# A change to a kernel

A Trainium2 kernel in raw Bass. Each change is traced through the code before it is run; then its result is given, and at the end why.

## The inputs

From the reference program:

~~~python
D_MODEL = 1024
BATCH = 1
SEQ = 256
DEPTH = 2
N_MIXERS = 2
D_FF = 2816
NORM_EPS = 1e-6
N_NORMS = 6
MACARON_WEIGHT = 0.5
GLA_HEADS = 4
GLA_DK = D_MODEL // 2
GLA_DV = D_MODEL
GLA_HK = GLA_DK // GLA_HEADS
GLA_HV = GLA_DV // GLA_HEADS
GLA_RANK = 16
GLA_GATE_NORMALIZER = 16.0
GLA_CHUNK = 64
GLA_IN = 2 * GLA_DK + 2 * GLA_DV + GLA_RANK
SSD_EXPAND = 2
SSD_DI = SSD_EXPAND * D_MODEL
SSD_HEADDIM = 64
SSD_HEADS = SSD_DI // SSD_HEADDIM
SSD_STATE = 128
SSD_GROUPS = 8
SSD_HPG = SSD_HEADS // SSD_GROUPS
SSD_CONV = 4
SSD_CHUNK = 64
SSD_CONV_DIM = SSD_DI + 2 * SSD_GROUPS * SSD_STATE
SSD_IN = SSD_DI + SSD_CONV_DIM + SSD_HEADS
kernel_name = 'hybrid_gla_ssd_macaron_sandwich'
_drawn_inputs = setup_inputs
def setup_inputs(seed: int = 0) -> dict:
    key = jax.random.key(seed)
    ks = jax.random.split(key, 20)
    f32 = jnp.float32
    n_gla = (DEPTH + 1) // 2
    n_ssd = DEPTH // 2
    def nrm(k, shape, scale):
        return jax.random.normal(k, shape, f32) * scale
    x = nrm(ks[0], (BATCH, SEQ, D_MODEL), 1.0)
    ffn_w_gate = nrm(ks[1], (DEPTH, 2, D_MODEL, D_FF), D_MODEL ** -0.5)
    ffn_w_up = nrm(ks[2], (DEPTH, 2, D_MODEL, D_FF), D_MODEL ** -0.5)
    ffn_w_down = nrm(ks[3], (DEPTH, 2, D_FF, D_MODEL), D_FF ** -0.5)
    norm_gain = 1.0 + nrm(ks[4], (DEPTH, N_NORMS, D_MODEL), 0.05)
    gla_w_in = nrm(ks[5], (n_gla, D_MODEL, GLA_IN), D_MODEL ** -0.5)
    gla_w_gk2 = nrm(ks[6], (n_gla, GLA_RANK, GLA_DK), GLA_RANK ** -0.5)
    gla_b_gk = nrm(ks[7], (n_gla, GLA_DK), 0.1)
    gla_norm = 1.0 + nrm(ks[8], (n_gla, GLA_DV), 0.05)
    gla_w_out = nrm(ks[9], (n_gla, GLA_DV, D_MODEL), GLA_DV ** -0.5)
    ssd_w_in = nrm(ks[10], (n_ssd, D_MODEL, SSD_IN), D_MODEL ** -0.5)
    ssd_conv_w = nrm(ks[11], (n_ssd, SSD_CONV, SSD_CONV_DIM), SSD_CONV ** -0.5)
    ssd_conv_b = nrm(ks[12], (n_ssd, SSD_CONV_DIM), 0.05)
    dt0 = jnp.exp(jax.random.uniform(ks[13], (n_ssd, SSD_HEADS), f32, math.log(1e-3), math.log(0.1)))
    ssd_dt_bias = dt0 + jnp.log(-jnp.expm1(-dt0))
    ssd_A_log = jnp.log(jax.random.uniform(ks[14], (n_ssd, SSD_HEADS), f32, 1.0, 16.0))
    ssd_D = 1.0 + nrm(ks[15], (n_ssd, SSD_HEADS), 0.1)
    ssd_norm = 1.0 + nrm(ks[16], (n_ssd, SSD_DI), 0.05)
    ssd_w_out = nrm(ks[17], (n_ssd, SSD_DI, D_MODEL), SSD_DI ** -0.5)
    return {'x': x, 'ffn_w_gate': ffn_w_gate, 'ffn_w_up': ffn_w_up, 'ffn_w_down': ffn_w_down,
            'norm_gain': norm_gain, 'gla_w_in': gla_w_in, 'gla_w_gk2': gla_w_gk2, 'gla_b_gk': gla_b_gk,
            'gla_norm': gla_norm, 'gla_w_out': gla_w_out, 'ssd_w_in': ssd_w_in, 'ssd_conv_w': ssd_conv_w,
            'ssd_conv_b': ssd_conv_b, 'ssd_dt_bias': ssd_dt_bias, 'ssd_A_log': ssd_A_log, 'ssd_D': ssd_D,
            'ssd_norm': ssd_norm, 'ssd_w_out': ssd_w_out}
def setup_inputs(seed=0):
    import zlib
    import numpy as np
    out = dict(_drawn_inputs(seed))
    spreads = {}
    factors = {}
    for name, (base, spread) in spreads.items():
        noise = np.random.default_rng([zlib.crc32(name.encode()), seed]).standard_normal(out[name].shape)
        drawn = base * np.exp(spread * noise) if base else spread * noise
        out[name] = __import__('jax').numpy.asarray(drawn.astype(out[name].dtype))
    for name, factor in factors.items():
        out[name] = (out[name] * factor).astype(out[name].dtype)
    return out
~~~

## The kernel

This version passes the check below. Parts that the changes do not touch are left out, as marked.

~~~python
import itertools
from contextlib import ExitStack
import concourse.bass as bass
from concourse import mybir
ALU = mybir.AluOpType
ACT = mybir.ActivationFunctionType
F32 = mybir.dt.float32
F32R = mybir.dt.float32r
P = 128
T = 256
NT = T // P
D = 1024
KD = D // P
D_FF = 2816
UW = 256
UNIT = KD * UW
# ... lines 17 to 26 left out
CONV = 4
NEVER = -1.0e30
SLOT_P1, SLOT_P2, SLOT_P3, SLOT_O = 0, 1, 2, 3
# ... lines 30 to 87 left out
        self.eng, self.sem, self.base, self.k = eng, sem, 0, 0
# ... lines 89 to 97 left out
        self.before = self.base + self.k
# ... lines 99 to 102 left out
def trunk(nc, x, ffn_w_gate, ffn_w_up, ffn_w_down, norm_gain, gla_w_in, gla_w_gk2, gla_b_gk,
          gla_norm, gla_w_out, ssd_w_in, ssd_conv_w, ssd_conv_b, ssd_dt_bias, ssd_A_log, ssd_D,
          ssd_norm, ssd_w_out, out):
    with ExitStack() as ctx:
        def sb(name, shape, dt=F32):
            return ctx.enter_context(nc.sbuf_tensor(name, shape, dt))
        def sem(name):
            return ctx.enter_context(nc.semaphore(name))
        raw = sb("raw", [P, 4, UNIT])
        ws = sb("ws", [P, 4, 2, UNIT], F32R)
        xres = sb("xres", [P, NT, D])
        xT = sb("xT", [P, KD, 2, T], F32R)
        hT = sb("hT", [P, 2, 2, 2, T], F32R)
        exps = sb("exps", [P, SSD_G * GROUP_COLS])
        scr = sb("scr", [P, 2, 2048])
        gpost = sb("gpost", [P, D])
        gcol = sb("gcol", [P, 12 * KD])
        feat = sb("feat", [P, 4, CONV - 1 + T])
        ca = sb("ca", [P, 4, T])
# ... lines 122 to 126 left out
        zf = sb("zf", [P, NT, 256])
# ... lines 128 to 136 left out
        pcol = sb("pcol", [P, 2, P])
        r_wide = vs[:, 0, :]
        sums, low_sums = fm, ca
# ... lines 140 to 145 stand in the diff
        wgk = xdt[0:GLA_RANK, :, :].rearrange("p t n -> p (t n)")
        lrT = dx[0:GLA_RANK, 0, :]
        dtT = xw[0:SSD_H, 0, :]
        csT = dx[0:SSD_H, 0, :]
        cs_rows = nc.dram_tensor("cs_rows", (SSD_H, T), F32, kind="Internal").ap()
# ... lines 151 to 155 left out
        ps = ctx.enter_context(nc.psum_tensor("ps", [P, 8, 512], F32))
        grow = zf[0:12 * KD, 0, 0:P]
        JUNK = scr[:, 1, 0:D]
# ... lines 159 to 162 left out
        SP, E0, ROOT, ROOTP, ME0, MH, RPOST, TMP, MHP, RPRE, TMPP = (
# ... lines 164 to 169 left out
        A, B, C, E = 4, 5, 6, 7
# ... lines 171 to 173 left out
        lo_done = [sem(f"lo_done{s}") for s in range(4)]
        tile_mm = [sem(f"tile_mm{s}") for s in range(4)]
# ... lines 176 to 203 left out
        p1_out, p2_out, p3_out = sem("p1_out"), sem("p2_out"), sem("p3_out")
# ... lines 205 to 207 left out
        upd_mm, state_done = sem("upd_mm"), sem("state_done")
        in_mm, off_mm = sem("in_mm"), sem("off_mm")
        y_done, y_sq, y_out, yn_done = sem("y_done"), sem("y_sq"), sem("y_out"), sem("yn_done")
# ... lines 211 to 216 stand in the diff
        block = ctx.enter_context(nc.Block())
        @block.sync
        def _(sp):
            def at(value):
                return value if isinstance(value, int) else sp.snap(value)
            def cols(w, col, n=UW):
                return w.rearrange("(k p) n -> p k n", p=P)[:, :, bass.ds(col, n)]
            def load_cols(slot, w, col, count):
                dst = raw[:, slot, :].rearrange("p (k n) -> p k n", k=KD)
                src = cols(w, at(col))
                if count is not None:
                    sp.wait_ge(lo_done[slot], count)
# ... lines 229 to 231 left out
            def load_two(slot, w, col0, col1, count):
                dst = raw[:, slot, :].rearrange("p (k c n) -> p k c n", k=KD, c=2)
                starts = at(col0), at(col1)
                if count is not None:
                    sp.wait_ge(lo_done[slot], count)
                for c, col in enumerate(starts):
                    sp.dma_start(dst[:, :, c, :], cols(w, col, P)).then_inc(loaded[slot], 16)
            def load_rows(slot, w, row, count):
                dst = raw[:, slot, :].rearrange("p (j n) -> p j n", j=2)
                starts = at(row), at(row + P)
                if count is not None:
                    sp.wait_ge(lo_done[slot], count)
# ... lines 244 to 255 left out
            def load_first(ph, slot):
# ... lines 257 to 259 left out
                if kind == "ffn":
                    wg, wu = ffn_w_gate[layer, which], ffn_w_up[layer, which]
                    for s in range(2):
                        if used_before(ph, s):
                            sp.wait_ge(lo_done[s], used_before(ph, s))
# ... lines 265 to 476 left out
        def _(act):
            def hi(slot, count):
                act.wait_ge(loaded[slot], (count + 1) * 32)
                if not (isinstance(count, int) and count == 0):
                    act.wait_ge(tile_mm[slot], count * 2)
                act.activation(ws[:, slot, 0, :], raw[:, slot, :], ACT.Copy).then_inc(hi_done[slot], 1)
            def hi_last(n, n0):
                act.wait_ge(loaded[SLOT_P3], (n + n0[SLOT_P3]) * 32)
                act.wait_ge(tile_mm[SLOT_P1], (n + n0[SLOT_P1]) * 2)
                act.activation(ws[:, SLOT_P1, 0, :], raw[:, SLOT_P3, :], ACT.Copy).then_inc(hi_done[SLOT_P3], 1)
            def hi_out_last(n, n0):
                act.wait_ge(loaded[SLOT_P3], (n + 1 + n0[SLOT_P3]) * 32)
                act.wait_ge(tile_mm[SLOT_P3], (n - 1 + n0[SLOT_P3]) * 2)
                act.activation(ws[:, SLOT_P3, 0, :], raw[:, SLOT_P3, :], ACT.Copy).then_inc(hi_done[SLOT_P3], 1)
            def tiles_out(slot, count, banks, outs, done, scales=(1.0, 1.0)):
# ... lines 492 to 497 stand in the diff
                else:
                    act.wait_ge(tile_mm[SLOT_P3], 2 * used_before(b, SLOT_P3) - 1 + t)
                act.activation(JUNK[:, n * 512:(n + 1) * 512], ps[:, 2 * t + n, :], ACT.Square,
# ... lines 501 to 531 left out
            def x_high(b, t, ks):
                for k in ks:
                    act.wait_ge(xnT, 8 * b + 4 * t + k // 2 + 1)
                    act.activation(xT[:, k, 0, t * P:(t + 1) * P], ps[:, A + k // 2, (k % 2) * P:(k % 2 + 1) * P],
                                   ACT.Copy, scale=gcol[:, 16 * b + k:16 * b + k + 1]).then_inc(xT_hi, 1)
            def gate_up_hi(unit, q, first=None):
# ... lines 538 to 545 left out
                if first is not None:
                    for s in range(2):
                        if used_before(first, s):
                            act.wait_ge(tile_mm[s], 2 * used_before(first, s))
                c = slice(q * QW, (q + 1) * QW)
                act.activation(ws[:, 0:2, 0, c], raw[:, 0:2, c], ACT.Copy).then_inc(gu_hi, 1)
            def gate(unit, t, bank):
                act.wait_ge(gu_mm, unit * 2 + t + 1)
                act.activation(fm[:, t, :], ps[:, bank + t, 0:UW], ACT.Silu, scale=RPRE[t]).then_inc(silu_g, 1)
            def hT_high(edge, t, bank):
                act.wait_ge(hT_mm, edge * 2 + t + 1)
                act.activation(hT[:, 0, :, 0, t * P:(t + 1) * P], ps[:, bank + t, 0:T].rearrange("p (j n) -> p j n", j=2),
                               ACT.Copy).then_inc(h_hi, 1)
            def low_out(unit, s):
                act.wait_ge(gu_mm, unit * 2 + s + 1)
                act.activation(low_sums[:, 2 * s:2 * s + 2, :], ps[:, A + 2 * s:A + 2 * s + 2, T:2 * T],
                               ACT.Copy).then_inc(low_copied, 1)
# ... lines 563 to 565 left out
            def hT_high_wide(n, par):
                act.wait_ge(h_full, n + 1)
                act.activation(hT[:, par, :, 0, :], sums[:, 2:4, :], ACT.Copy).then_inc(h_hi, 2)
            def boundary(b):
# ... lines 570 to 573 left out
                if b == 0:
                    act.wait_ge(gains_T, 1)
                    act.activation(gcol[:, :], ps[:, 3, 0:12 * KD], ACT.Copy).then_inc(gains_done, 1)
# ... lines 577 to 626 left out
            def ffn(ph):
                units, hiddens, inner = gate_units_before(ph), hidden_before(ph), inner_before(ph)
                n0 = first_use(ph)
                if ph + 1 < NPH and not unscaled(ph + 1):
                    act.wait_ge(params_in, 16 * 11)
                    act.wait_ge(small_mm, 1)
                    act.activation(sw[:, :, 0, 0:SSD_H], dtw[:, :, :], ACT.Copy).then_inc(small_hi, 1)
# ... lines 634 to 686 left out
            def gla_start(ph, n0):
                unit = gate_units_before(ph)
                def pair_out(t):
                    act.wait_ge(gu_mm, unit * 2 + t + 1)
                    act.wait_ge(r_done, NT * ph + t + 1)
                    act.activation(zf[:, t, :], ps[:, t, 0:UW], ACT.Copy, scale=RPRE[t]).then_inc(p2_out, 1)
                    act.wait_ge(r_squared, 1)
                    act.activation(vs[:, t, :], ps[:, t, UW:2 * UW], ACT.Copy, scale=R2[:, t:t + 1]).then_inc(p3_out, 1)
# ... lines 695 to 697 left out
                act.activation(lrT, ps[0:GLA_RANK, C, 0:T], ACT.Copy).then_inc(small_out, 1)
# ... lines 699 to 727 left out
            def ssd_start(ph, n0):
                unit = gate_units_before(ph)
                def pair_out(t):
                    act.wait_ge(gu_mm, unit * 2 + t + 1)
                    act.activation(zf[:, t, :], ps[:, t, 0:UW], ACT.Copy).then_inc(p3_out, 1)
                    act.activation(zn[:, t, :], ps[:, t, UW:2 * UW], ACT.Copy).then_inc(zn_out, 1)
                def feature_out(slot, count, c, out, done):
                    act.wait_ge(tile_mm[slot], count * 2 + c + 1)
                    act.activation(out, ps[:, A + c, 0:T], ACT.Copy).then_inc(done, 1)
                act.wait_ge(small_mm, 2)
                act.activation(dtT, ps[0:SSD_H, 2, 0:T], ACT.Copy).then_inc(small_out, 1)
# ... lines 739 to 747 left out
                act.activation(csT, ps[0:SSD_H, E, 0:T], ACT.Copy).then_inc(cs_copied, 1)
# ... lines 749 to 759 left out
                for c in range(4):
                    act.wait_ge(conv_step, 16 if c > 1 else 8)
                    tile = c if c < 2 else 8 * c
                    act.activation(fm[:, c, :], ca[:, c, :], ACT.Silu, bias=pcol[:, 1, tile:tile + 1]).then_inc(feat_done, 1)
            def mixer(ph, kind, n):
# ... lines 765 to 768 left out
                def body(g, proj, scan, outp):
# ... lines 770 to 775 left out
                    def gate_silu():
# ... lines 777 to 781 left out
                        act.wait_ge(p3_out if ssd else p2_out, 2 * (g - 1 + G) + 2)
                        act.activation(zs[:, :, :], zf[:, :, :], ACT.Silu).then_inc(zs_done, 1)
# ... lines 784 to 794 left out
                    def p3_tile(o, t, bank):
                        act.wait_ge(tile_mm[SLOT_P3], (o + n0[SLOT_P3]) * 2 + t + 1)
                        act.activation((zf if ssd else vs)[:, t, :], ps[:, bank, 0:T], ACT.Copy,
# ... lines 798 to 802 left out
                                           bias=EPS_COL[1.0 / 16]).then_inc(root_y, 1)
                    second = ssd and isinstance(g, int) and g == 2
                    if scan and not tail and not (ssd and first) and not second:
                        gate_silu()
# ... lines 807 to 814 stand in the diff
                        for j in range(2):
                            act.activation(hT[:, par, j, 0, :], ps[:, bank if scan or j == 0 else B, j * T:(j + 1) * T], ACT.Copy,
                                           scale=pcol[:, 1, bass.ds(2 * g + (gain0 - 4 + j), 1)]).then_inc(yT_hi, 1)
                    if outp and (proj or not scan) and not second:
                        transposed(C)
                    def rows_out():
                        act.wait_ge(tok_T, g - 1 + G + 1)
                        act.wait_ge(tok_mul, 4 * (g - 1))
                        act.activation(xtok[:, :, :].rearrange("p t n -> p (t n)"), ps[:, E, :], ACT.Copy).then_inc(tok_out, 1)
                    if scan and not second and not (tail and ssd):
                        act.wait_ge(tok_T, g - 1 + G + 1)
                        if ssd:
                            if not first:
                                act.wait_ge(tok_mul, 4 * (g - 1))
                            act.activation(xtok[:, :, :].rearrange("p t n -> p (t n)"), ps[:, E, :],
                                           ACT.Copy).then_inc(tok_out, 1)
                        else:
                            act.activation(xw[:, 0, 0:P], ps[:, E, 0:P], ACT.Copy).then_inc(tok_out, 1)
                    if second:
                        gate_silu()
                    if proj and not (first and ssd):
                        if first:
                            act.wait_ge(zs_done, 1)
                        elif ahead:
                            hi_last(n, n0)
                        else:
                            hi(SLOT_P3, g + n0[SLOT_P3])
                        if second:
                            transposed(C)
                            rows_out()
# ... lines 845 to 853 stand in the diff
                    if first and ssd:
                        hi(SLOT_P1, g + n0[SLOT_P1] + 1)
                        gate_silu()
                        act.wait_ge(zs_done, G + 1)
                        act.activation(zf[:, :, :], zn[:, :, :], ACT.Copy).then_inc(p3_out, 2)
                        decays(g)
                        tiles_out(SLOT_P2, g + n0[SLOT_P2], 0, [feat[:, 2 + c, CONV - 1:] for c in range(2)], p2_out)
                        act.wait_ge(y_done, g)
                        squares()
                        hi(SLOT_P2, g + n0[SLOT_P2] + 1)
# ... lines 864 to 866 left out
                    if ahead and not ssd:
                        act.wait_ge(p2_out, 2 * (g + G) + 2)
                        act.activation(xtok, zf[:, :, :], ACT.Silu).then_inc(zs_done, 1)
# ... lines 870 to 900 left out
                    if ahead and ssd:
                        act.wait_ge(tok_T, g + G + 1)
                        act.wait_ge(tok_mul, 4 * g)
                        act.activation(xtok[:, :, :].rearrange("p t n -> p (t n)"), ps[:, E, :], ACT.Copy).then_inc(tok_out, 1)
# ... lines 905 to 940 left out
        def _(dve):
            step = Links(dve, dve_step)
            def lo(slot, count):
                dve.wait_ge(hi_done[slot], count + 1)
                low_part(slot, slice(0, UNIT)).then_inc(lo_done[slot], 1)
            def lo_last(count):
                dve.wait_ge(hi_done[SLOT_P3], count + 1)
                dve.tensor_tensor(ws[:, SLOT_P1, 1, :], raw[:, SLOT_P3, :], ws[:, SLOT_P1, 0, :].bitcast(F32),
                                  ALU.subtract).then_inc(lo_done[SLOT_P3], 1)
            def lo_half(slot, count, h):
# ... lines 951 to 953 left out
                if h == 1:
                    ins.then_inc(lo_done[slot], 1)
# ... lines 956 to 978 left out
            def x_update(b, t, n):
                c = slice(n * 512, (n + 1) * 512)
                dve.wait_ge(post_read, 4 * (b - 1) + 2 * t + n + 1)
                dve.scalar_tensor_tensor(out=xres[:, t, c], in0=GAINED[t][:, c], scalar=RPOST[t], in1=xres[:, t, c],
                                         op0=ALU.mult, op1=ALU.add).then_inc(x_ready, 1)
            def pre_root(b, t):
# ... lines 985 to 988 left out
                newton(RPRE[t], MHP[t], TMPP[t], lambda ins: ins.then_inc(r_done, 1))
# ... lines 990 to 1046 left out
            def boundary(b):
# ... lines 1048 to 1067 left out
                if mixed:
# ... lines 1069 to 1074 left out
                    dve.tensor_copy(ws[:, 0:2, 0, quarter], raw[:, 0:2, quarter]).then_inc(gu_hi, 1)
# ... lines 1076 to 1162 left out
            def gla_start(ph, n0):
# ... lines 1164 to 1169 left out
                dve.tensor_tensor(lrT, lrT, ps[0:GLA_RANK, E, 0:T], ALU.mult).then_inc(lr_scaled, 1)
# ... lines 1171 to 1186 left out
                dve.tensor_tensor_scan(out=z, data0=reset, data1=g16, initial=0.0, op0=ALU.mult,
                                       op1=ALU.add).then_inc(gla_dve, 1)
# ... lines 1189 to 1198 left out
            def decayed(g, count, which):
                dve.wait_ge(p1_out, count + 2)
                def part(o, to, of, n):
                    return dve.scalar_tensor_tensor(out=fm[:, o, to:to + n], in0=ca[:, o % 2, of:of + n],
                                                    scalar=1.0 if o % 2 else P ** -0.5,
                                                    in1=exps[:, bass.ds(g * T + (o * 1024 + of), n)],
                                                    op0=ALU.mult, op1=ALU.mult)
                for o in which:
                    if o < 2:
                        part(o, 0, 0, T).then_inc(feat_done, 1)
                        continue
                    near, far, through = (3, 0, 2) if o == 2 else (0, 3, 1)
                    step.start(part(o, far * CH, near * CH, CH))
                    part(o, CH, CH, 2 * CH)
# ... lines 1213 to 1225 stand in the diff
                            ins = dve.scalar_tensor_tensor(out=ca[:, c, :], in0=src, scalar=tap, in1=ca[:, c, :],
                                                           op0=ALU.mult, op1=ALU.add)
                        ins.then_inc(conv_step, 1)
            def ssd_start(ph, n0):
# ... lines 1230 to 1233 left out
                step(dve.tensor_tensor(v[TA], ps[:, E, 0:NT * SSD_H].rearrange("p (t h) -> p t h", t=NT),
                                       over_t(hb[:, 2, :]), ALU.add))
# ... lines 1236 to 1257 left out
                dve.wait_ge(p1_out, 2 * G + 2)
# ... lines 1259 to 1262 left out
                dve.wait_ge(p2_out, 2 * G + 2)
# ... lines 1264 to 1266 left out
                dve.wait_ge(tile_mm[slot], count * 2)
                dve.tensor_copy(ws[:, slot, 0, :], raw[:, slot, :]).then_inc(hi_done[slot], 1)
                lo(slot, count)
            def mixer(ph, kind, n):
# ... lines 1271 to 1305 left out
                def body(g, proj, scan, outp):
# ... lines 1307 to 1312 left out
                    c0 = g * 2 + 2 * G
                    def transposed(bank):
                        par = 0 if scan else 1
                        for j in range(2):
                            dve.wait_ge(yT_hi, 2 * (g - 2 + G) + (2 if scan else j + 1))
                            dve.scalar_tensor_tensor(out=hT[:, par, j, 1, :],
                                                     in0=ps[:, bank if scan or j == 0 else B, j * T:(j + 1) * T],
                                                     scalar=pcol[:, 1, bass.ds(2 * g + (gain0 - 4 + j), 1)],
                                                     in1=hT[:, par, j, 0, :].bitcast(F32), op0=ALU.mult,
                                                     op1=ALU.subtract).then_inc(yT_lo, 1)
                    if not scan and not ssd:
                        gate_up_lo(gate_units_before(ph + 1), 0)
                    if outp and (proj or not scan):
# ... lines 1326 to 1334 stand in the diff
                    if proj and not (first and ssd) and not second:
                        if ssd:
                            x_convolved()
                        if ahead:
                            lo_last(g + n0[SLOT_P3])
                        else:
                            lo(SLOT_P3, g + n0[SLOT_P3])
# ... lines 1342 to 1344 left out
                    if scan:
                        if ssd:
                            dve.wait_ge(e_out, g)
                            cb = bcb[:, P:3 * P].rearrange("p (t i) -> p t i", t=2)
                            dve.wait_ge(decay_done, g)
                            decay = exps[:, bass.ds(g * GROUP_COLS - GROUP_COLS, GROUP_COLS)].rearrange("p (h t i) -> p h t i", h=HPG, t=NT)
                            for t in range(NT):
                                dve.tensor_tensor(wm[:, t, :, :], decay[:, :, t, :],
# ... lines 1353 to 1360 stand in the diff
                            else:
                                if tail:
                                    lo_half(*out_unit(n - 2, n, n0), 1)
                                state_copied()
# ... lines 1365 to 1377 left out
                    if ahead and not ssd:
                        decayed(g, c0, (1, 3, 0))
                    if proj and not ahead and not paired_first:
                        lo(SLOT_P1, g + n0[SLOT_P1] + 1)
                    if scan and not ssd and not tail:
                        state_copied()
                    if ahead and not ssd:
                        lo(*out_unit(n - 1, n, n0))
                    if paired_first:
# ... lines 1387 to 1394 stand in the diff
                        if not first:
                            dve.wait_ge(yT_mm, g - 1 + G)
                        if ssd:
# ... lines 1398 to 1401 left out
                            step(dve.tensor_tensor(y_all, ps[:, A, :], dx[:, :, :].rearrange("p t n -> p (t n)"), ALU.add))
# ... lines 1403 to 1416 left out
                        else:
                            dve.wait_ge(zs_done, g - 1 + G + 1)
                            for t in range(NT):
                                dve.wait_ge(y_sq, 2 * (g - 1 + G) + t + 1)
                                dve.tensor_tensor(yn[:, t, :], ps[:, A + t, 0:256], (xtok if tail else zs)[:, t, :],
                                                  ALU.mult).then_inc(y_out, 1)
                            if proj:
                                decayed(g, c0, (2,))
                    if first and ssd:
                        dve.wait_ge(p1_out, c0 + 2)
# ... lines 1427 to 1434 stand in the diff
                    if first and ssd:
                        norm(g, tail)
                    if ssd and ahead:
# ... lines 1438 to 1440 left out
                    if scan and not (first and ssd) and not second:
# ... lines 1442 to 1444 left out
                    if first and ssd:
                        dve.wait_ge(p2_out, c0 + 2)
                        convolution(g, 2)
# ... lines 1448 to 1481 left out
        def _(pe):
# ... lines 1483 to 1503 left out
            def down_half(slot, par, t, n, first=False, last=False, second=None, middle=None,
                          js=(0, 1)):
                for j in js:
                    if j == 1 and second is not None:
                        pe.wait_ge(yT_lo, second)
                    if j == 1 and middle is not None:
                        middle()
                    for a, b in ((0, 0), (0, 1), (1, 0)):
                        off = j * D + n * 512
                        mm = pe.matmul(ps[:, 2 * t + n, :], hT[:, par, j, a, t * P:(t + 1) * P], ws[:, slot, b, off:off + 512],
                                       start=(first and j + a + b == 0), stop=(last and j == 1 and a == 1),
                                       skip_group_check=True)
                if n == 1:
                    if js[-1] == 1:
                        mm.then_inc(tile_mm[slot], 1)
# ... lines 1519 to 1539 left out
            def parts_by_weight(low, tile):
# ... lines 1541 to 1549 left out
                pe.wait_ge(lo_done[low[0]], low[1] + 1)
# ... lines 1551 to 1553 left out
            def feature_tiles(slot, banks, columns=(0, 1), free=None, low=None):
                for c in columns:
                    if free is not None:
                        pe.wait_ge(free[0], free[1] + c + 1)
                    def tile(k, of_w, of_x, start, stop):
                        off = k * UW + c * P
# ... lines 1560 to 1565 stand in the diff
                        return pe.matmul(ps[:, banks + t, 0:UW], xT[:, k, of_x, t * P:(t + 1) * P],
                                         ws[:, slot if home is None else home, of_w, k * UW:(k + 1) * UW],
                                         start=start, stop=stop, skip_group_check=True)
                    parts_by_weight(low if t == tiles[0] else None, tile).then_inc(tile_mm[slot], 1)
            def open_banks(banks):
                zeros = zr[:, :].rearrange("p (o n) -> p o n", o=1).broadcast_to([P, 4, P])
                for b in banks:
                    pe.matmul(ps[:, b, :].rearrange("p (o n) -> p o n", o=4), zr[:, :], zeros, start=True,
                              stop=False, skip_group_check=True)
            def split(slot, count):
                pe.wait_ge(lo_done[slot], count + 1)
# ... lines 1577 to 1579 left out
            def first_pair(ph, between=None):
                units = gate_units_before(ph)
                def part(t, k, a, b, stop=False):
                    return pe.matmul(ps[:, t, :].rearrange("p (s n) -> p s n", s=2), xT[:, k, a, t * P:(t + 1) * P],
                                     ws[:, 0:2, b, k * UW:(k + 1) * UW], start=(k + a + b == 0), stop=stop,
                                     skip_group_check=True)
# ... lines 1586 to 1617 left out
            def ffn(ph):
# ... lines 1619 to 1638 left out
                def inner_sweep(u):
                    unit = u + units
                    first = isinstance(u, int) and u == 1
                    def weights(s, j, k, b):
                        return ws[:, s, b, k * UW + j * P:k * UW + (j + 1) * P]
                    def quarter_of(q):
                        return 2 * q, 2 * q + 1
                    for q in range(NQ):
                        pe.wait_ge(gu_hi, unit * NQ + (q + 1))
                        for s, j in itertools.product(range(2), range(2)):
                            if q == 0 and j == 0 and not first:
                                pe.wait_ge(h_done, u * 2 + (2 * hiddens + s - 1))
                            for k in quarter_of(q):
                                pe.matmul(ps[:, A + 2 * s + j, :], weights(s, j, k, 0),
                                          xT[:, k, :, :].rearrange("p a n -> p (a n)"), start=(k == 0), stop=False,
                                          skip_group_check=True)
# ... lines 1655 to 1682 left out
                def down_ready(unit, t, slot, count):
                    pe.wait_ge(lo_done[slot], count + 1)
# ... lines 1685 to 1742 left out
            def small(width, ph, bank, ready):
                for k in range(KD):
                    pe.wait_ge(xT_lo, 16 * ph + 8 + (k + 1 if ready is None else ready))
                    for a, b in ((0, 0), (0, 1), (1, 0)):
                        mm = pe.matmul(ps[0:width, bank, 0:T], sw[:, k, a, 0:width], xT[:, k, b, :],
                                       start=(k == 0 and a + b == 0), stop=(k == KD - 1 and a == 1),
                                       skip_group_check=True)
                mm.then_inc(small_mm, 1)
            def gla_start(ph, n0):
# ... lines 1752 to 1765 left out
                low = high(SLOT_P3, n0[SLOT_P3])
                pe.wait_ge(post_read, 4 * ph)
                feature_tiles(SLOT_P3, 2, low=low)
            def ssd_start(ph, n0):
# ... lines 1770 to 1809 left out
                low = high(SLOT_P3, n0[SLOT_P3] + 1)
# ... lines 1811 to 1813 left out
                for t in range(NT):
                    pe.matmul(ps[0:SSD_H, E, t * P:(t + 1) * P], dtv[:, DA, t, :], tri[:, :], start=True, stop=True,
                              skip_group_check=True)
# ... lines 1817 to 1820 left out
                low = high(SLOT_O, n0[SLOT_O] - 1)
# ... lines 1822 to 1824 left out
            def mixer(ph, kind, n):
# ... lines 1826 to 1828 left out
                def body(g, proj, scan, outp):
                    if not scan and not outp:
# ... lines 1831 to 1833 left out
                    last = not proj and not scan
                    ahead = isinstance(g, int) and g == n - 1
                    tail = scan and not proj
                    c0 = g * 2 + 2 * G
                    if proj:
                        low = high(SLOT_P1, g + n0[SLOT_P1])
# ... lines 1840 to 1846 stand in the diff
                    def transpose_rows(bank, o=g - 2, other=None):
                        second = bank if other is None else other
                        for t in range(NT):
                            pe.wait_ge(yn_done, 2 * (o + G) + t + 1)
                            for j in range(2):
                                mm = pe.transpose(ps[:, bank if j == 0 else second, j * T + t * P:j * T + (t + 1) * P],
# ... lines 1853 to 1863 left out
                    def scores(o, bank):
# ... lines 1865 to 1871 left out
                        else:
                            for c in range(4):
                                i, r = slice(c * CH, (c + 1) * CH), slice((c % 2) * CH, (c % 2 + 1) * CH)
                                mm = pe.matmul(ps[r, bank, c * CH:(c + 1) * CH], fm[:, 1, i], fm[:, 0, i], start=True, stop=True,
                                               skip_group_check=True)
                            for to, keys, queries in ((CH, 3, 1), (3 * CH, 2, 0)):
                                mm = pe.matmul(ps[0:CH, bank, to:to + CH], fm[:, 3, keys * CH:(keys + 1) * CH],
                                               fm[:, 2, queries * CH:(queries + 1) * CH], start=True, stop=True,
                                               skip_group_check=True)
                        mm.then_inc(e_mm, 1)
                    def add_output(o, tiles=(0, 1), last=False):
# ... lines 1883 to 1890 left out
                        if opens and ssd:
                            pe.wait_ge(p2_out, 2 * G + 4)
# ... lines 1893 to 1907 left out
                    if outp and proj and not second:
                        pe.wait_ge(p3_out, c0)
                        transpose_rows(C)
                    if paired_first:
                        low = high(SLOT_P2, g + n0[SLOT_P2])
                        pe.wait_ge(p2_out, 2)
                        pe.wait_ge(p3_out, 2)
                        token_tiles(SLOT_P2, 0, low=low)
                    if scan and proj:
                        pe.wait_ge(feat_done, 4 * (g - 1 + G) + (2 if ssd else 4))
                        pe.wait_ge(p3_out, 2 * (g - 1 + G) + 2)
                        rows(g - 1)
# ... lines 1920 to 1932 stand in the diff
                    if scan and proj:
                        if outp:
                            pe.wait_ge(yT_lo, 2 * (g - 2 + G) + 2)
                        scores(g - 1, C)
                    if first and ssd:
                        low = high(SLOT_P2, g + n0[SLOT_P2])
                        pe.wait_ge(zn_out, 2)
                        feature_tiles(SLOT_P2, 0, (0,), low=low)
                        pe.wait_ge(p1_out, c0 + 2)
                    if outp and proj:
                        add_output(g - 2)
                    elif last and ssd:
# ... lines 1945 to 1954 left out
                    if scan:
# ... lines 1956 to 1962 left out
                        if proj and not first:
                            pe.wait_ge(p2_out, c0 + 2)
                        if ssd:
                            pe.matmul(ps[:, E, 0:256], bcb[:, 0:P], xw[:, 0, :], start=True, stop=True,
                                      skip_group_check=True).then_inc(upd_mm, 1)
                            pe.wait_ge(w_done, 2 * (g - 1 + G) + 2)
                        else:
                            pe.matmul(ps[:, E, 0:256], xw[:, 0, 0:P], vs[:, 0, :], start=True, stop=True,
                                      skip_group_check=True).then_inc(upd_mm, 1)
                        if paired_first:
                            low = high(SLOT_P3, g + n0[SLOT_P3])
                            token_tiles(SLOT_P3, 2, (0,), low=low)
                            pe.wait_ge(w_done, 2)
                            pe.wait_ge(p1_out, c0 + 2)
                        if tail:
                            pe.wait_ge(p3_out, 2 * (g - 1 + G) + 2)
                        if ssd:
# ... lines 1980 to 1987 left out
                            pe.matmul(ps[:, B, 0:256], fm[:, 3, P:2 * P], st[:, 0, :], start=True, stop=True,
                                      skip_group_check=True).then_inc(off_mm, 1)
                        else:
                            for t in range(NT):
                                pe.matmul(ps[:, A + t, 0:256], wm[:, t, 0, :], vs[:, t, :], start=True, stop=(t == 0),
                                          skip_group_check=True)
                            pe.wait_ge(state_done, g)
                            pe.matmul(ps[:, B, 0:256], fm[:, 2, P:2 * P], st[:, 0, :], start=False, stop=True,
                                      skip_group_check=True).then_inc(off_mm, 1)
# ... lines 1997 to 2003 left out
                    if ahead:
                        low = high(SLOT_P3, g + n0[SLOT_P3])
# ... lines 2006 to 2021 left out
                    elif proj:
                        low = high(SLOT_P3, g + n0[SLOT_P3])
# ... lines 2024 to 2027 left out
            def warm(count):
                zeros = zr[:, :].rearrange("p (o n) -> p o n", o=1).broadcast_to([P, 4, P])
                for _ in range(count):
                    pe.matmul(ps[:, 0, :].rearrange("p (o n) -> p o n", o=4), zr[:, :], zeros, start=True, stop=True,
                              skip_group_check=True)
# ... lines 2033 to 2066 left out
~~~

## The check

Each version is built for the chip and then run in the instruction-level simulator with its race detector on. The run must end, and the outputs must be finite and agree with the reference within bounds. A version can fail by a data race, a semaphore race, a deadlock, NaN or inf, wrong values, a read of memory that it has not written, or a refusal by the build. The simulator fills memory that was never written with NaN and refuses most reads of bytes that still belong to an earlier tile. The race detector takes semaphore waits and drains, with what follows from them, as order. Queue order serves between TensorE's matmuls and transposes, except in the row-tile case below; on another engine it does not order a compute instruction's write after an earlier compute instruction's read, whatever the distance. It also counts as data races, when nothing orders them, two engines on one PSUM bank and 32-partition quadrant, reads included; two matmuls from different row tiles of one tiling mode into one bank and quadrant; and two Pool instructions in which different Q7 cores both read or both write the same 16 partitions, the cores being counted from each operand's start partition. A wait on an engine's compute instruction covers its earlier compute instructions. Most reads of SBUF or PSUM bytes last written under another tensor's name are refused, padding included.

## Change 1, to the kernel above

~~~diff
--- before.py
+++ after.py
@@ -140,6 +140,7 @@
         xtok = scr[:, 0, 0:512].rearrange("p (t n) -> p t n", t=NT)
         st = scr[:, 0, 512:1280].rearrange("p (c n) -> p c n", c=3)
         bcb = scr[:, 0, 1280:1664]
+        halves = [scr[:, 1, o:o + 512] for o in (512, 1536)]
         zn = scr[:, 1, D:D + 512].rearrange("p (t n) -> p t n", t=NT)
         prow = zs[:, 0, 0:2 * P].rearrange("p (a n) -> p a n", a=2)
         lrw = exps[:, 0:KD * GLA_RANK].rearrange("p (k n) -> p k n", k=KD)
@@ -211,6 +212,7 @@
         zs_done, zn_out = sem("zs_done"), sem("zn_out")
         yT_mm, yT_hi, yT_lo = sem("yT_mm"), sem("yT_hi"), sem("yT_lo")
         root_y = sem("root_y")
+        joined = sem("joined")
         root_step, root_pool = sem("root_step"), sem("root_pool")
         def gain_row(j):
             return norm_gain.rearrange("l n d -> (l n) d")[j:j + 1, :].broadcast_to([P, D])
@@ -492,6 +494,12 @@
                 for c in range(2):
                     act.wait_ge(tile_mm[slot], count * 2 + c + 1)
                     act.activation(outs[c], ps[:, banks + c, 0:T], ACT.Copy, scale=scales[c]).then_inc(done, 1)
+            def halves_out(slot, count, banks, done, earlier):
+                for c in range(2):
+                    act.wait_ge(tile_mm[slot], count * 2 + c + 1)
+                    if earlier is not None:
+                        act.wait_ge(joined, earlier + c + 1)
+                    act.activation(halves[c], ps[:, banks + c, :], ACT.Copy).then_inc(done, 1)
             def post_square(b, t, n):
                 if n == 0:
                     act.wait_ge(y_half, NT * (b - 1) + t + 1)
@@ -807,8 +815,11 @@
                     if proj:
                         if not ssd:
                             act.wait_ge(feat_done, 4 * (g + G))
-                        tiles_out(SLOT_P1, g + n0[SLOT_P1], A,
-                                  [feat[:, c, CONV - 1:] if ssd else ca[:, c, :] for c in range(2)], p1_out)
+                        if scan and ssd and not first:
+                            halves_out(SLOT_P1, g + n0[SLOT_P1], A, p1_out, None if second else 4 * (g - 2) - 2)
+                        else:
+                            tiles_out(SLOT_P1, g + n0[SLOT_P1], A,
+                                      [feat[:, c, CONV - 1:] if ssd else ca[:, c, :] for c in range(2)], p1_out)
                     def transposed(bank):
                         act.wait_ge(yT_mm, g - 2 + G + 1)
                         par = 0 if scan else 1
@@ -845,9 +856,11 @@
                             act.wait_ge(off_mm, G + 1)
                             for c in range(2, 4):
                                 feature(1, c)
-                        tiles_out(SLOT_P2, g + n0[SLOT_P2], 0 if first else A,
-                                  [feat[:, 2 + c, CONV - 1:] if ssd else zf[:, c, :] for c in range(2)], p2_out,
-                                  (1.0, 1.0) if ssd else RPRE)
+                        if ssd:
+                            halves_out(SLOT_P2, g + n0[SLOT_P2], A, p2_out, 4 * (g - 2))
+                        else:
+                            tiles_out(SLOT_P2, g + n0[SLOT_P2], 0 if first else A, [zf[:, c, :] for c in range(2)], p2_out,
+                                      RPRE)
                     if scan and ssd:
                         act.wait_ge(e_mm, g - 1 + G + 1)
                         act.activation(bcb[:, :], ps[:, B if tail else C, 0:384], ACT.Copy).then_inc(e_out, 1)
@@ -1213,13 +1226,19 @@
                     step.wait()
                     dve.tensor_scalar(fm[:, o, near * CH:(near + 1) * CH], fm[:, o, far * CH:(far + 1) * CH],
                                       edl[:, 0, bass.ds(4 * g + through, 1)], None, ALU.mult).then_inc(feat_done, 1)
-            def convolution(g, c0, taps=range(CONV)):
+            def join(g, c, count):
+                dve.wait_ge(p1_out if c < 2 else p2_out, count + c % 2 + 1)
+                dve.tensor_tensor(feat[:, c, CONV - 1:], halves[c % 2][:, 0:T], halves[c % 2][:, T:2 * T],
+                                  ALU.add).then_inc(joined, 1)
+            def convolution(g, c0, taps=range(CONV), wide=False):
                 for k in taps:
                     for j in range(2):
                         c = c0 + j
                         tile = 2 * g + c if c < 2 else g + 8 * c
                         src, tap = feat[:, c, k:k + T], pcol[:, 0, bass.ds(tile + 32 * k, 1)]
                         if k == 0:
+                            if wide:
+                                dve.wait_ge(joined, 4 * (g - 2) + c + 1)
                             ins = dve.tensor_scalar(ca[:, c, :], src, tap, None, ALU.mult)
                         else:
                             dve.wait_ge(conv_step, 16 * g + (4 * c0 + 2 * k + j - 1))
@@ -1326,9 +1345,10 @@
                         transposed(C)
                     second = ssd and isinstance(g, int) and g == 2
                     def x_convolved(between=None):
-                        dve.wait_ge(p1_out, c0 + 2)
+                        for c in range(2):
+                            join(g, c, c0)
                         dve.wait_ge(feat_done, 4 * (g + G))
-                        convolution(g, 0, range(CONV // 2))
+                        convolution(g, 0, range(CONV // 2), True)
                         if between is not None:
                             between()
                         convolution(g, 0, range(CONV // 2, CONV))
@@ -1353,8 +1373,9 @@
                                                   cb[:, t, :].rearrange("p (h i) -> p h i", h=1).broadcast_to([P, HPG, P]),
                                                   ALU.mult).then_inc(w_done, 1)
                             if ahead:
-                                dve.wait_ge(p2_out, c0 + 2)
-                                convolution(g, 2)
+                                for c in range(2, 4):
+                                    join(g, c, c0)
+                                convolution(g, 2, wide=True)
                             if second:
                                 lo(SLOT_P3, g + n0[SLOT_P3])
                                 x_convolved(state_copied)
@@ -1387,8 +1408,9 @@
                         lo(SLOT_P1, g + n0[SLOT_P1] + 1)
                     if proj:
                         if ssd and not ahead and not first and not second:
-                            dve.wait_ge(p2_out, c0 + 2)
-                            convolution(g, 2)
+                            for c in range(2, 4):
+                                join(g, c, c0)
+                            convolution(g, 2, wide=True)
                         elif not ssd and not ahead:
                             decayed(g, c0, (1, 3, 0))
                     if scan:
@@ -1427,8 +1449,9 @@
                         dve.wait_ge(feat_done, 4 * (g + G))
                         convolution(g, 0)
                     if second:
-                        dve.wait_ge(p2_out, c0 + 2)
-                        convolution(g, 2)
+                        for c in range(2, 4):
+                            join(g, c, c0)
+                        convolution(g, 2, wide=True)
                         norm(g, tail)
                     if proj and not ahead:
                         lo(SLOT_P2, g + n0[SLOT_P2] + 1)
@@ -1560,6 +1583,21 @@
                         return pe.matmul(ps[:, banks + c, 0:T], ws[:, slot, of_w, off:off + P], xT[:, k, of_x, :],
                                          start=start, stop=stop, skip_group_check=True)
                     parts_by_weight(low if c == columns[0] else None, tile).then_inc(tile_mm[slot], 1)
+            def wide_tiles(slot, banks, columns=(0, 1), free=None, low=None):
+                for c in columns:
+                    if free is not None:
+                        pe.wait_ge(free[0], free[1] + c + 1)
+                    def weights(k, b):
+                        return ws[:, slot, b, k * UW + c * P:k * UW + (c + 1) * P]
+                    for k in range(KD):
+                        pe.matmul(ps[:, banks + c, :], weights(k, 0), xT[:, k, :, :].rearrange("p a n -> p (a n)"),
+                                  start=(k == 0), stop=False, skip_group_check=True)
+                    if low is not None and c == columns[0]:
+                        pe.wait_ge(lo_done[low[0]], low[1] + 1)
+                    for k in range(KD):
+                        mm = pe.matmul(ps[:, banks + c, 0:T], weights(k, 1), xT[:, k, 0, :], start=False,
+                                       stop=(k == KD - 1), skip_group_check=True)
+                    mm.then_inc(tile_mm[slot], 1)
             def token_tiles(slot, banks, tiles=(0, 1), home=None, low=None):
                 for t in tiles:
                     def tile(k, of_w, of_x, start, stop):
@@ -1840,7 +1878,9 @@
                         if scan and not first:
                             pe.wait_ge(y_out, c0 - 2)
                         second = ssd and isinstance(g, int) and g == 2
-                        if scan:
+                        if scan and ssd and not first:
+                            wide_tiles(SLOT_P1, A, (0, 1), (p2_out, c0 - 2), low)
+                        elif scan:
                             feature_tiles(SLOT_P1, A, (0, 1), (p2_out, c0 - 2), low)
                         else:
                             feature_tiles(SLOT_P1, A, low=low)
@@ -1920,13 +1960,13 @@
                     if proj and not first:
                         low = high(SLOT_P2, g + n0[SLOT_P2])
                         if second:
-                            feature_tiles(SLOT_P2, A, (0,), (p1_out, c0), low)
+                            wide_tiles(SLOT_P2, A, (0,), (p1_out, c0), low)
                             pe.wait_ge(p3_out, c0)
                             transpose_rows(C)
-                            feature_tiles(SLOT_P2, A, (1,), (p1_out, c0))
+                            wide_tiles(SLOT_P2, A, (1,), (p1_out, c0))
                         elif ssd:
                             pe.wait_ge(p1_out, c0 + 2)
-                            feature_tiles(SLOT_P2, A, low=low)
+                            wide_tiles(SLOT_P2, A, low=low)
                         else:
                             pe.wait_ge(p1_out, c0 + 2)
                             token_tiles(SLOT_P2, A, low=low)
~~~

### Trace

1. Hunks in order.
- `halves`: two 512-column views of `scr[:, 1]`, at 512:1024 and 1536:2048. `zn` holds 1024:1536 and `JUNK` holds 0:1024.
- New semaphore `joined`.
- ScalarE `halves_out`: copies a full 512-column bank A+c into `halves[c]`, optionally after a wait on `joined`.
- ScalarE P1: for `scan and ssd and not first`, `halves_out` replaces `tiles_out`.
- ScalarE P2: for `ssd`, `halves_out` with `earlier = 4 * (g - 2)`.
- VectorE `join`: adds the two 256-column halves into `feat[:, c, 3:]` and increments `joined`. `convolution` gains `wide`.
- VectorE `x_convolved`: two joins before the `feat_done` wait. The ahead, middle and second places of P2 also get two joins each.
- TensorE `wide_tiles`, used for P1 and P2 of SSD groups with g >= 2.

2. `wide_tiles` arithmetic. For each k, weights(k,0) of [128,128] meets `xT[:, k, :, :]` as 2*256 = 512 moving columns, which fills one bank. `start=(k == 0)` covers the whole 2 KiB bank, and the Trainium skill's PSUM page says such a start clears the bits of the bank and overwrites. The second sweep adds weights(k,1) times the high part into columns 0:256, whose bits are set. Columns 0:256 then hold high*high plus low weight*high x, and 256:512 hold high weight*low x. Their sum is the same three products as before. Operand form and dtypes match `inner_sweep`, and 512 fp32 is the bank limit, so the form is legal.

3. Banks 4 and 5. The P1 sweep keeps `(p2_out, c0 - 2)`, waiting for c0-2+c+1, the copy of the previous group's bank A+c; the `y_out` wait stands before it. The P2 sweep waits for `p1_out` per column at g = 2, and for both columns elsewhere. The ScalarE copy that frees a bank now reads all 512 columns before its increment. The new columns 256:512 are therefore covered by the same release.

4. `joined` numbering. `body` is entered for SSD with group 0 done by `ssd_start` (its VectorE waits are `p1_out` 2*G+2) and g = 1 as `first`, which keeps `tiles_out`. Joins begin at g = 2. Group 2 gives 1,2 (c=0,1) and 3,4 (c=2,3); group 3 gives 5 to 8. `convolution` waits `4 * (g - 2) + c + 1`: 1..4 at g = 2 and 5..8 at g = 3. These agree.

5. Reuse of `halves`. P1 at g = 3 has earlier = 4*1-2 = 2 and waits 3 and 4, the joins of group 2's P2 halves. P2 at g = 3 has earlier = 4 and waits 5 and 6, group 3's own P1 joins. At g = 2, P1 has None; P2 has earlier = 0 and waits 1 and 2. The numbers protect each buffer. Whether those joins can always come before the ScalarE wait depends on queue order, which follows.

6. Middle trip, g = 4. ScalarE order: P1 halves, then in the `proj` block hi(P3), P2 halves (waits `joined` 9 and 10), then the `e_out` copy. VectorE order: under `if proj and not (first and ssd) and not second`, `x_convolved()` runs joins 9 and 10 after `p1_out`, before `dve.wait_ge(e_out, g)`. The joins need nothing that ScalarE issues after its P2 halves on the printed lines. The order holds.

7. Trip g = 2, `second` true. ScalarE: P1 halves need no `joined`. Then comes the block `if proj and not (first and ssd)`: hi(P3), `transposed(C)`, `rows_out()`, `act.wait_ge(off_mm, G + 1)`, two `feature(1, c)` calls, then `halves_out(SLOT_P2, ..., 4 * (g - 2))`. Its c = 0 pass executes `act.wait_ge(joined, 1)`. Only after it stands
`act.activation(bcb[:, :], ps[:, B if tail else C, 0:384], ACT.Copy).then_inc(e_out, 1)`.

8. VectorE at g = 2. Where is the first join? The early `x_convolved()` is guarded by `not second`, so it is skipped. The only other call for this trip is `x_convolved(state_copied)` under `if second:` inside `if scan: if ssd:`. That branch opens with `dve.wait_ge(e_out, g)`, here `e_out` >= 2, followed by the `decay_done` wait and the weight products. The first `joined` increment is behind `e_out` >= 2.

9. Can `e_out` reach 2 earlier? The printed increment stands under `if scan and ssd`, one per scanning trip. Trip g = 1 gives 1 and trip g = 2 gives 2; the wait value g fits exactly that count, since any extra earlier increment would let VectorE read `bcb` before its copy. The second increment is behind ScalarE's `joined` >= 1 in program order, and the Trainium skill describes the ScalarE queue as strict FIFO. VectorE is also FIFO, so the later join cannot pass its `e_out` wait. The cycle is ScalarE P2 halves -> `joined` 1 -> VectorE `x_convolved` -> `e_out` 2 -> ScalarE `bcb` copy, which sits after the P2 halves.

10. Did the earlier version have this cycle? There, `tiles_out` for P2 wrote `feat[:, 2 + c]` directly and waited only for `tile_mm`, so the `bcb` copy followed without any VectorE step of x. The edge is new, made by sharing two halves between P1 and P2.

11. Remaining places. The join writes `feat` on VectorE after VectorE's own tap reads of the previous group. ScalarE used to overwrite those bytes at the same queue positions, and `p1_out` or `p2_out` now carries to VectorE the order that ScalarE had there. The read after the join is ordered by `wide`'s wait on `joined`. `halves[0]` shares columns with `JUNK`; the `squares` body is left out, so its columns are not known. `join` has two SBUF inputs over the same partitions, so no quadrant mismatch arises. At the ahead trip `x_convolved` precedes `e_out`, and the P2 joins follow `e_out` while ScalarE's next waits come later, so no cycle shows there.

12. Weighing. The arithmetic, banks and semaphore numbers hold. The circular wait at g = 2 is on fixed queue order and does not depend on timing. Possible overlaps with unseen users of `scr[:, 1]` are only conjecture. The forecast is that ScalarE and VectorE stop in the second SSD group's trip and the run never ends.

Verdict before the run: it deadlocks (chance of passing: 4 in 100).

### Result

The version deadlocked.

~~~text
DeadlockException: Deadlock detected!
simulate(): machine quiescent with 6 timeline(s) still parked — deadlock:
  Core 0: ACT waits for DVE, DVE waits for ACT.
  The program has branches, so an instruction said to be still to come may never run.
  Core 0: ACT is stuck at I-2034 (Activation, kernel.py:502): joined (Sem215) is 0 and must be >= 1. DVE I-4023 (TensorTensor, kernel.py:1231) would add 1, but comes 4 instructions after I-4017, where DVE is stuck; 11 more instructions would add to it.
  Core 0: DVE is stuck at I-4017 (EventSemaphore, just before kernel.py:1372): e_out (Sem199) is 1 and must be >= 2. ACT I-2039 (Activation, kernel.py:866) would add 1, but comes 3 instructions after I-2034, where ACT is stuck; 3 more instructions would add to it.
  Core 0: PE is stuck at I-8117 (EventSemaphore, just before kernel.py:2006): e_out (Sem199) is 1 and must be >= 2. ACT I-2039 (Activation, kernel.py:866) would add 1, but comes 3 instructions after I-2034, where ACT is stuck; 3 more instructions would add to it.
  Core 0: SP is stuck at I-9364 (FusedRegOps, just before kernel.py:233): lo_done2 (Sem110) is 24 and must be >= 25. DVE I-4021 (TensorTensor, kernel.py:970) would add 1, but comes 3 instructions after I-4017, where DVE is stuck; 6 more instructions would add to it.
  Core 0: PL is stuck at I-773 (EventSemaphore, just before kernel.py:432): y_sq (Sem206) is 10 and must be >= 12. ACT I-2063 (Activation, kernel.py:801) would add 1, but comes 22 instructions after I-2034, where ACT is stuck; 7 more instructions would add to it.
~~~

## Trying a fix

Steps 7 to 9 found it: ACT, at line 502, needs `joined` 1, which DVE adds at line 1231 behind its wait for `e_out` 2, owed by ACT at line 866. Trip 2 must run both x joins before that wait; only `p1_out` need precede them.

~~~diff
--- before.py
+++ after.py
@@ -1346,6 +1346,7 @@
                     second = ssd and isinstance(g, int) and g == 2
                     def x_convolved(between=None):
-                        for c in range(2):
-                            join(g, c, c0)
+                        if not second:
+                            for c in range(2):
+                                join(g, c, c0)
                         dve.wait_ge(feat_done, 4 * (g + G))
                         convolution(g, 0, range(CONV // 2), True)
@@ -1365,4 +1366,7 @@
                     if scan:
                         if ssd:
+                            if second:
+                                for c in range(2):
+                                    join(g, c, c0)
                             dve.wait_ge(e_out, g)
                             cb = bcb[:, P:3 * P].rearrange("p (t i) -> p t i", t=2)
~~~

The stalled VectorE had reached the `e_out` wait, so joins placed just before it can run after `p1_out` and release both P2 copies. The counts stay 1 and 2, then 3 and 4. `feat` is rewritten behind the `p1_out` that already ordered ScalarE's old write. The risk left is in unprinted lines: `squares`, in this trip or a later one, may touch the columns of `halves`, and the deadlock would have hidden that. A pass is more likely than not. Chance of passing: 77 in 100.

The patched version passed the check.

The run confirms that both joins can precede the `e_out` wait; the patched version was not run on a chip. The patch cures the fault and keeps every part of the change. It gives up only that in trip 2 the joins stand ahead of the weight products on VectorE. The forecast's order for `feat` behind `p1_out` rests partly on left-out lines. No other printed trip needs the same mend.

## Why change 1 failed

The rule: two in-order queues, each waiting for an increment that only the other issues, and issues behind its own wait, never proceed. The order and waits come from the code; the Trainium skill's PSUM page gives both queues as strict FIFO. Before the change, the P2 copies of this trip waited for TensorE alone, so no VectorE step from behind the `e_out` wait stood ahead of the `bcb` copy. A chip would hang too (not run).

The trace in hindsight. The forecast was right, and by the true cause; steps 7 to 9 decided it and hold. Recounted: joins 1 to 4 at g = 2, 5 to 8 at g = 3, waits 3 and 4 for P1 and 5 and 6 for P2 at g = 3, and 9 and 10 for P2 at g = 4 all hold. Step 3 is wrong in one detail: at g = 2 the `p2_out` counts of the P1 sweep belong to group 1's P2 copies, which read banks 0 and 1 (`tiles_out(SLOT_P2, g + n0[SLOT_P2], 0, ...)` under `if first and ssd:`), not A+c. Those copies follow group 1's P1 copies of A+c on the ScalarE queue, so the wait still covers the release and the verdict does not change.

Step 11 left the columns of `squares` open because its body is not printed, and its order for `feat` rested partly on left-out lines. The patched version keeps the same `halves` and the same joins into `feat`, so the check found no fault there.

To carry over. When a change makes one engine wait for a step of another before reusing a shared buffer, find that step's place on the other queue in every kind of trip, special ones such as `second` included, and check that no wait ahead of it needs something the first engine issues after its new wait.
